# A change to a kernel

A Trainium2 kernel in raw Bass. Each change is traced through the code before it is run; then its result is given, and at the end why.

## The inputs

From the reference program:

~~~python
D_MODEL = 1024
BATCH = 1
SEQ = 256
DEPTH = 2
GRID_W = 64
CTX_LEN = 256
N_BRANCH = 3
BRANCH_W = 1024
Q_BLOCK = 128
EPS = 1e-6
ROPE_BASE = 10000.0
NEG_INF = -1e30
MLA_HEADS = 8
MLA_NOPE = 64
MLA_ROPE = 32
MLA_V = 128
MLA_Q_RANK = 384
MLA_KV_RANK = 256
DIFF_HEADS = 8
DIFF_HD = 64
DIFF_V = 2 * DIFF_HD
SWA_HEADS = 16
SWA_KV_HEADS = 4
SWA_GROUP = SWA_HEADS // SWA_KV_HEADS
SWA_HD = 64
WINDOW = 128
IN_SPLITS = (MLA_Q_RANK, MLA_KV_RANK, MLA_ROPE,
             DIFF_HEADS * 2 * DIFF_HD, DIFF_HEADS * 2 * DIFF_HD, DIFF_HEADS * DIFF_V,
             SWA_HEADS * SWA_HD, SWA_KV_HEADS * SWA_HD, SWA_KV_HEADS * SWA_HD,
             N_BRANCH * BRANCH_W, N_BRANCH * D_MODEL)
D_IN = sum(IN_SPLITS)
DEPTH_2 = 4
N_MIXERS = 3
CHUNK = 128
A_WIDTH = 2 * D_MODEL
A_GROUPS = 8
A_GROUP_DIM = A_WIDTH // A_GROUPS
HEAD_DIM = 128
B_HEADS = D_MODEL // HEAD_DIM
B_PATTERNS = ((128, 1), (512, 4), (2048, 16))
N_B_GROUPS = len(B_PATTERNS)
B_WIDTH = B_HEADS * HEAD_DIM
def setup_inputs(seed=0):
    out = dict(first_inputs(seed))
    for name, value in second_inputs(seed + 1).items():
        if name != "x":
            out[name + "_2"] = value
    return out
def setup_inputs(seed=0):
    import zlib
    import numpy as np
    out = dict(_drawn_inputs(seed))
    spreads = {}
    factors = {'b_mod': 3.304,
     'norm_g': 3.666,
     'mla_q_norm': 8.0,
     'mla_kv_norm': 8.0,
     'diff_subln': 6.383,
     'swa_sink': 8.0,
     'b_q_gain_2': 5.345,
     'b_k_gain_2': 6.35}
    for name, (base, spread) in spreads.items():
        noise = np.random.default_rng([zlib.crc32(name.encode()), seed]).standard_normal(out[name].shape)
        drawn = base * np.exp(spread * noise) if base else spread * noise
        out[name] = __import__('jax').numpy.asarray(drawn.astype(out[name].dtype))
    for name, factor in factors.items():
        out[name] = (out[name] * factor).astype(out[name].dtype)
    return out
~~~

## The kernel

This version passes the check below. Parts that the changes do not touch are left out, as marked.

~~~python
import math
from contextlib import ExitStack
import concourse.bass as bass
import numpy as np
from concourse import mybir
F32 = mybir.dt.float32
F32R = mybir.dt.float32r
ALU = mybir.AluOpType
ACT = mybir.ActivationFunctionType
AX_X = mybir.AxisListType.X
P = 128
D = 1024
KD = D // P
CTX_TILES = (0, 1)
LAT_TILES = (2, 3)
ALL_TILES = CTX_TILES + LAT_TILES
EPS = 1e-6
NEG = -1e30
QR, KVR, ROT, NOPE, MV, MH = 384, 256, 32, 64, 128, 8
# ... lines 20 to 22 left out
OFF_QC, OFF_KV, OFF_DQ, OFF_DK, OFF_DV = 0, 384, 672, 1696, 2720
# ... lines 24 to 29 left out
PART_SLOTS = 4
# ... lines 31 to 64 left out
    def up(self, name, key=None):
        self.count[name] = self.count.get(name, 0) + 1
        self.seen[name, key] = (name, self.count[name])
        return self.sem(name), 1
    def same(self, name, key, other):
        self.seen[name, key] = (other, self.count[other])
    def emptying(self, name, key, job):
        self.seen[name, key] = ("emptied", job)
    def at(self, name, key=None):
        if not self.known:
            return self.sem(name), 1
        other, value = self.known[name, key]
        if other == "emptied":
            return self.emptied(value)
        return self.sem(other), value
# ... lines 80 to 85 left out
    def filled(self, key):
        b, n = self.bank(key)
        return self.sem(f"bank{b}_filled"), n
    def emptied(self, key):
        b, n = self.bank(key)
        return self.sem(f"bank{b}_emptied"), n
    def empties(self, key):
        return self.sem(f"bank{self.bank(key)[0]}_emptied"), 1
class Unit:
    def __init__(self, kind, key, tiles, left, src, rows, col, width, **more):
        self.kind, self.key, self.tiles, self.left, self.width = kind, key, tiles, left, width
        kt = rows // P
        self.chunks = [(src, k, min(KT, kt - k), col, width) for k in range(0, kt, KT)]
        self.kt = kt
        self.more = more
        self.at = []
        self.riders = []
        self.pfirst = self.plast = None
def plan():
    steps, chunks, to_split = [], [], []
    def modulation_unit(l, j):
        return Unit("mod", ("mod", l, j), (0,), ("cond",), ("w_mod", l), D, 512 * j, 512)
    def gemm(*args, **more):
        return place(Unit(*args, **more))
    riding = [(sums, m) for sums in (modulation_unit(*lj) for lj in SUMMED) for m in range(D // (P * KT))]
    def place(u):
        u.pfirst = len(to_split)
        for n, chunk in enumerate(u.chunks):
            u.at.append(len(chunks))
            if u.kind != "mod":
                to_split.append(len(chunks))
            chunks.append(chunk)
            if u.key in CARRIERS and n % 2:
                sums, m = riding.pop(0)
                sums.at.append(len(chunks))
                u.riders.append((n, sums, m))
                chunks.append(sums.chunks[m])
        u.plast = len(to_split) - 1
        steps.append(("gemm", u, None))
        if u.riders and u.riders[-1][2] == len(u.riders[-1][1].chunks) - 1:
            steps.append(("modulation",) + u.riders[-1][1].key[1:])
        return u
    def with_turn(before):
        n = max(n for n, step in enumerate(steps) if step[0] == "gemm")
        steps[n] = ("gemm", steps[n][1], before)
    steps.append(("condition",))
    steps.append(("norm", 0, ALL_TILES))
    for l in (0, 1):
        qt = ALL_TILES if l == 0 else LAT_TILES
        w_in = ("w_in", l)
        if l == 0:
# ... lines 137 to 143 left out
            steps.append(("split_h", (2, 3)))
            place(modulation_unit(0, 3))
# ... lines 146 to 156 stand in the diff
        pend = []
        for j in range(4):
            gemm("mla_kv", ("ukv", l, j), ("keys", "ctx", "lat"), ("ckv", l), ("mla_w_ukv", l), KVR, 384 * j, 384,
# ... lines 160 to 197 left out
        for name, col, tiles in (("dq", OFF_DQ, qt), ("dk", OFF_DK, ALL_TILES)):
# ... lines 199 to 227 left out
        for j in range(2):
# ... lines 229 to 235 stand in the diff
        steps.append(("turn_h2", i, 1))
# ... lines 237 to 282 left out
                gemm("add", ("x2", i, q), LAT_TILES, ("by",), ("b_w_out_2", j), D, 512 * q, 512, j=q, by_tile=q == 0)
# ... lines 284 to 309 left out
    return CTX_TILES if t in CTX_TILES else ALL_TILES
# ... lines 311 to 314 left out
def program(nc, dram, out, known):
    ctx = ExitStack()
    with ctx:
        S = Signals(nc, ctx, known)
        steps, chunks, to_split = plan()
        units = [s[1] for s in steps if s[0] == "gemm"]
        top = [(nc.sbuf_base + 63) // 64 * 64]
        def place(name, shape, dt=F32, at=None):
            size = 4 * int(np.prod(shape[1:]))
            where = top[0] if at is None else at
            if at is None:
                top[0] += (size + 31) // 32 * 32
            return nc.alloc_sbuf_tensor_at(name, shape, dt, offset=where)
        X_AT = top[0]
        X = place("x", [P, 4, D])
        H_AT = top[0]
        HH = place("h_high", [P, KD, 512], F32R)
        HL = place("h_low", [P, KD, 512], F32R)
        RAW = place("w_raw", [P, RAW_SLOTS, KT, 512])
        WH_AT = top[0]
        WH = place("w_high_part", [P, PART_SLOTS, KT, 512], F32R)
        WL = place("w_low_part", [P, PART_SLOTS, KT, 512], F32R)
        MORE = place("w_raw_more", [P, 2 * PART_SLOTS, KT, 512], at=WH_AT)
        STG = place("stage", [P, 3072])
        PTS = place("probs_turned", [P, 1536])
        MODROW = PTS[:, 1024:1280]
        RT = place("rope_tmp", [P, 512])
        R = top[0]
        K16 = 16384
# ... lines 344 to 346 left out
        KH = place("k_high", [P, 8, 512], F32R, at=R + K16)
# ... lines 348 to 356 left out
        V = place("v", [P, 4, D], at=R + 2 * K16)
# ... lines 358 to 362 left out
        ACC_T = place("acc_turned", [P, KD, 512], at=R + 4 * K16)
        YH = place("y_high", [P, KD, 512], F32R, at=R)
        YL = place("y_low", [P, KD, 512], F32R, at=R + K16)
        MC = place("mla_c", [P, 4, QR + KVR + ROT], at=R + 3 * K16 + 20480)
        CH = place("c_high", [P, 5, 512], F32R, at=R + 3 * K16)
        CL = place("c_low", [P, 5, 512], F32R, at=R + 3 * K16 + 10240)
# ... lines 369 to 378 stand in the diff
        JUNK = place("squares_junk", [P, 2, D], at=R)
        U = place("a_u", [P, 2, 2048], at=R)
        VV = place("a_v", [P, 2, 2048], at=R + K16)
        WIDEH = place("wide_high", [P, 16, 256], F32R, at=R + 2 * K16)
# ... lines 383 to 385 left out
        WST = place("a_ws_turned", [P, 8, P], at=R + 4 * K16 + 12288)
        QTB = place("b_q_turned", [P, NBG, BH, 256], at=R)
        KTB = place("b_k_turned", [P, NBG, BH, 256], at=R + 24576)
# ... lines 389 to 393 left out
        XC = place("c_x", [P, 2, 2048], at=R)
        YC = place("c_y", [P, 2, 2048], at=R + K16)
        MT = place("c_pool_matrix", [P, 4, 384], at=R + 4 * K16)
        IDENT = place("ident", [P, P])
# ... lines 398 to 402 left out
        VCOL = place("vec_cols", [P, NVEC])
        VCOL2 = place("vec2_cols", [P, NVEC2])
        CCOL = place("cond_cols", [P, 2 * KD])
        COND = place("cond", [P, KD, 2])
        SIGC = place("cond_sigmoid", [P, KD, 2])
        UNUSED = place("table_results", [P, 32])
        MODV = place("mod_cols", [P, 2, 24, 2])
        HA = place("h_scale", [P, 2, KD, 2])
# ... lines 411 to 423 left out
        STAT = place("stats", [P, 3, 32])
# ... lines 425 to 428 left out
        banks = [ctx.enter_context(nc.psum_tensor(f"bank{b}", [P, 512], F32)) for b in range(8)]
# ... lines 430 to 434 left out
        def stage(n):
            return STG[:, 512 * (n % 4):512 * (n % 4) + 512]
# ... lines 437 to 441 left out
        def spare(n):
            return STG[:, 2048 + 512 * (n % 2):2560 + 512 * (n % 2)]
        def ps(key):
            return banks[S.bank(key)[0]]
# ... lines 446 to 470 left out
        part_of = {c: n for n, c in enumerate(to_split)}
# ... lines 472 to 493 left out
        def left_high_low(left, k, t):
            if left[0] == "h" and left[1] < 2:
                return HH[:, k, P * t:P * t + P], HL[:, k, P * t:P * t + P]
            c = P * (t - 2)
            if left[0] == "h":
                return HH[:, k, c:c + P], HL[:, k, c:c + P]
            if left[0] == "by":
                return HH[:, k, 256 + c:256 + c + P], HL[:, k, 256 + c:256 + c + P]
            if left[0] == "wide":
                return WIDEH[:, k, c:c + P], WIDEL[:, k, c:c + P]
            if left[0] == "pool":
                return WIDEH[:, 4 * left[1] + k, c:c + P], WIDEL[:, 4 * left[1] + k, c:c + P]
            s = slice(P * t, P * t + P)
            if left[0] == "c":
                return CH[:, k, s], CL[:, k, s]
# ... lines 509 to 515 stand in the diff
        def gated_sum(u, t):
            j = u.more["j"]
# ... lines 518 to 520 left out
        def by_part(part, t, half):
            return part[:, 4 * half:4 * half + 4, 256 + P * (t - 2):256 + P * (t - 2) + P]
# ... lines 523 to 530 stand in the diff
                return S.emptied(("turn", "c", left[1], k))
            if left[0] == "ckv":
                return S.emptied(("turn", "c", left[1], 3 + k))
            if left[0] == "y":
                return S.emptied(("turn", "y", left[1], left[2], k))
            if left[0] == "acc" and left[1] == 0:
                return S.at("acc_split", k)
            if left[0] == "acc":
                return S.emptied(("turn", "acc", left[1], k))
            if left[0] == "by":
                return S.emptied(("turn", "by", t, k // 4))
            if left[0] == "wide":
                return S.emptied(("turn", "wide", left[1], k // 2))
            return S.emptied(("turn", "pool", 2 * left[1] + k // 2))
# ... lines 545 to 553 stand in the diff
            return [(t, h) for t in qt for h in range(HEADS[r])]
        def by_vector(u, n):
            return u.kind == "b_qk" or (n % 2 == 1 and u.kind == "mla_q")
        def parted(u, t):
            l, cols = u.key[1], slice(P * t, P * t + P)
# ... lines 559 to 736 left out
        def _(pe):
# ... lines 738 to 743 left out
            def take(pool, key):
                b = POOL[pool][turns[pool] % len(POOL[pool])]
                turns[pool] += 1
                if uses[b]:
                    pe.wait_ge(*S.nth(f"bank{b}_emptied", uses[b]))
                uses[b] += 1
                S.use_bank(key, b, uses[b])
                return b
            def fills(b):
                return S.up(f"bank{b}_filled")
            def once(event):
                sem, value = event
                if (str(sem), value) not in waited:
                    waited.add((str(sem), value))
                    pe.wait_ge(sem, value)
            def turn_late(n, pieces):
                for piece in pieces:
                    late.append((n, piece))
            def gemm_by_tile(u):
                step = 0
                for t in u.tiles:
                    b = take("wide", (u.key, t))
                    for n, (src, k0, kt, col, width) in enumerate(u.chunks):
# ... lines 767 to 773 left out
                        for kk in range(kt):
                            k = k0 + kk
                            once(left_ready(u.left, k, t))
                            high, low = left_high_low(u.left, k, t)
                            o = banks[b][:, 0:width]
                            wh, wl = WH[:, slot, kk, 0:width], WL[:, slot, kk, 0:width]
                            pe.matmul(o, high, wh, start=(k == 0), stop=False)
                            pe.matmul(o, high, wl, start=False, stop=False)
                            mm = pe.matmul(o, low, wh, start=False, stop=(k == u.kt - 1))
                        if n == len(u.chunks) - 1:
                            mm.then_inc(*fills(b))
                            if t == u.tiles[-1]:
# ... lines 786 to 795 stand in the diff
                    for n in range(len(u.chunks)):
# ... lines 797 to 908 left out
            def turn(key, parts, pool="turn", after=()):
                for event in after:
                    once(S.at(*event))
                b = take(pool, key)
                for src, col in parts:
                    p, m = src.shape
                    mm = pe.transpose(banks[b][0:m, col:col + p], src, IDENT[0:p, 0:p])
                mm.then_inc(*fills(b))
# ... lines 917 to 938 left out
            def sum_up(l, j):
# ... lines 940 to 946 left out
                mm.then_inc(*fills(b))
            def select(l, j, pool):
# ... lines 949 to 951 left out
                for f in range(4):
                    mm = pe.matmul(banks[b][:, 2 * f:2 * f + 2], MODROW[0:98, P * (f % 2):P * (f % 2) + P],
                                   SEL[0:98, f // 2, :], start=True, stop=True)
                mm.then_inc(*fills(b))
            def norm(l, tiles):
                pass
# ... lines 958 to 965 stand in the diff
                turn_late(1 if half else 2, [(("turn", "h2", i, k // 2),
                               [(X[:, t, P * kk:P * kk + P], 256 * (kk - k) + P * (t - 2))
# ... lines 968 to 970 left out
            def mla_norm(l, part, tiles):
                pass
            def turn_c(l, part, tiles):
                turn_late(3 if part == "kv" else 0,
                          [(("turn", "c", l, k), [(MC[:, t, P * k:P * k + P], P * t) for t in tiles], "turn4",
                            [("c_normed", (l, part))]) for k in C_PIECES[part]])
                if part == "kv":
                    rot = slice(QR + KVR - NOPE, QR + KVR + ROT)
                    turn_late(3, [(("turn", "rot", l), [(MC[:, t, rot], P * t) for t in tiles], "turn4",
                                   [("k_rot", l)])])
# ... lines 981 to 1217 left out
            def c_pool(q):
# ... lines 1219 to 1221 left out
                for h in range(2):
                    b = take("turn4", ("turn", "pool", 2 * q + h))
                    for n in range(2):
# ... lines 1225 to 1228 left out
                        mm = pe.matmul(o[:, P:256], XC[:, 1, c:c + P], MT[:, q, 256:384], start=False, stop=True)
                    mm.then_inc(*fills(b))
            def store():
# ... lines 1232 to 1238 stand in the diff
                        turn_acc=turn_acc, b_first=b_first,
# ... lines 1240 to 1245 left out
        def _(act):
# ... lines 1247 to 1259 left out
            def prepare(upto):
                while prepared[0] < min(upto, len(to_split)):
                    n = prepared[0]
                    c = to_split[n]
                    _, _, kt, _, width = chunks[c]
                    raw, landed = landing(c)
                    act.wait_ge(*landed)
                    act.wait_ge(*S.at("w_used", to_split[n - PART_SLOTS] if n >= PART_SLOTS else last_in_part[n]))
                    nc.scalar.activation(WH[:, n % PART_SLOTS, 0:kt, 0:width], raw[:, 0:kt, 0:width],
                                         ACT.Copy).then_inc(*S.up("w_high", c))
                    prepared[0] += 1
            def take_spare():
                n = spares[0]
                spares[0] += 1
                if n >= 2:
                    act.wait_ge(*S.nth("spare_read", n - 1))
                return spare(n)
            def gemm(u, turned):
                if turned and turns_inside(u):
                    prepare(u.plast + PART_SLOTS - 1)
                    turn_qk(turned)
                    turned = None
                if u.kind == "mod":
                    if u.key[2] == 3:
                        prepare(1)
                    take_modulation(u.key)
# ... lines 1286 to 1291 stand in the diff
                    if turned:
                        turn_piece(turned, n)
                if turned:
                    for n in range(len(u.tiles), len(turned.tiles)):
                        turn_piece(turned, n)
                if u.key in before_norm:
                    prepare(u.plast + PART_SLOTS + 1)
                if u.key[0] == "z" and u.key[2:] == (0, 0):
                    load_table(ACT.Exp)
# ... lines 1301 to 1313 left out
            def take_out(u, t):
                w = u.width
                for key in ((u.key, t),):
                    src = ps(key)
                    if u.kind == "update":
                        l, j = u.more["l"], u.more["j"]
                        cols = slice(512 * j, 512 * j + 512)
                        if j == 1 and t == u.tiles[0]:
                            load_table(ACT.Sqrt)
# ... lines 1323 to 1331 stand in the diff
                    if u.kind in ("rope", "swa_k") and t in LAT_TILES:
# ... lines 1333 to 1338 left out
                    if u.kind == "mla_c":
                        off = u.more["off"]
                        nc.scalar.copy(MC[:, t, off:off + w], src[:, 0:w]).then_inc(*S.empties(key))
# ... lines 1342 to 1430 left out
            def norm(l, tiles):
                if l == 0:
# ... lines 1433 to 1436 left out
                    last.then_inc(*S.up("squares", 0))
                for t in tiles if l > 1 else ():
# ... lines 1439 to 1443 left out
                    last = nc.scalar.activation(JUNK[:, t - 2, :], X[:, t, :], ACT.Square, accum_out=STAT[:, 0, t:t + 1])
                if l > 1:
                    last.then_inc(*S.up("squares", l))
# ... lines 1447 to 1474 stand in the diff
                    if k % 4 == 0:
                        act.wait_ge(*S.at("h_affine", (0, k // 4)))
                    dst = take_spare()
                    if k % 4 != 2:
                        act.wait_ge(*S.filled(key))
                        for s in range(2):
                            cols = slice(256 * s, 256 * s + 256)
                            last = nc.scalar.activation(dst[:, cols] if k % 2 else HH[:, k, cols], ps(key)[:, cols],
                                                        ACT.Identity, scale=HA[:, 0, k, s:s + 1],
                                                        bias=MODV[:, 0, k, s:s + 1])
                        if k % 4 == 0:
                            last.then_inc(*S.up("turned_high", key))
# ... lines 1487 to 1532 left out
                    high(("turn", "rot", l), KH[NOPE:MQ, 0, :], ps(("turn", "rot", l))[NOPE:MQ, :])
# ... lines 1534 to 1621 left out
            def turn_y(l, r, qt):
                a = P * qt[0]
                for k in range(KD):
# ... lines 1625 to 1627 left out
                    col = VEC["subln"] + l
                    high(key, YH[:, k, a:512], ps(key)[:, a:512], scale=VCOL[:, col:col + 1] if r == 1 else None)
            def turn_acc(l, qt, half):
                if half == 0:
                    prepare(by_key[("t", l, 2, 1)].pfirst + 1 + PART_SLOTS)
                a = P * qt[0]
                for k in range(4 * half, 4 * half + 4):
# ... lines 1635 to 1641 stand in the diff
                load_table(ACT.Exp)
# ... lines 1643 to 1722 left out
            def store():
                pass
# ... lines 1725 to 1731 stand in the diff
                        turn_acc=turn_acc, b_first=b_first,
# ... lines 1733 to 1738 left out
        def _(dve):
# ... lines 1740 to 1748 left out
            def prepare(upto):
                while prepared[0] < min(upto, len(to_split)):
                    c = to_split[prepared[0]]
                    _, _, kt, _, width = chunks[c]
                    dve.wait_ge(*S.at("w_high", c))
                    s = prepared[0] % PART_SLOTS
                    raw, _ = landing(c)
                    if prepared[0] < PART_SLOTS:
                        dve.wait_ge(*S.at("w_used", last_in_part[PART_SLOTS + prepared[0]]))
                    v.tensor_tensor(WL[:, s, 0:kt, 0:width], raw[:, 0:kt, 0:width],
                                    WH[:, s, 0:kt, 0:width].bitcast(F32), ALU.subtract).then_inc(*S.up("w_low", c))
                    prepared[0] += 1
                    if c in carried:
                        add_modulation(*carried[c])
# ... lines 1763 to 1811 left out
            def gemm(u, turned):
                if turned and turns_inside(u):
                    prepare(u.plast + PART_SLOTS - 1)
# ... lines 1815 to 1820 stand in the diff
                    take_out(u, t)
                    if turned:
                        turn_piece(turned, n)
                if turned:
                    for n in range(len(u.tiles), len(turned.tiles)):
                        turn_piece(turned, n)
                if u.key in before_norm:
                    prepare(u.plast + PART_SLOTS + 1)
            def take_out(u, t):
                for key in ((u.key, t),):
# ... lines 1831 to 1917 left out
                    elif kind == "update":
# ... lines 1919 to 1921 left out
                        dve.wait_ge(*S.emptied(("gate", l, s, j)))
                        if l == 0:
                            dve.wait_ge(S.sem(f"x{t}_back"), 16)
                        v.tensor_tensor(halves(RT[:, :]), halves(src[:, :]), gate(l, s, j),
                                        ALU.mult).then_inc(*S.empties(key))
# ... lines 1927 to 1933 stand in the diff
                        v.tensor_tensor(X[:, t, cols], X[:, t, cols], src[:, :], ALU.add).then_inc(*S.empties(key))
                        S.emptying("x_updated", (2 + u.key[1], t, j), key)
                    elif kind == "a_v":
                        spares[0] += 1
                        dve.wait_ge(*S.emptied(key))
                        v.memset(CC[:, 0, 0:1], 0.0).then_inc(*S.up("spare_read", key))
                        dve.wait_ge(*S.at("spare_read", key))
# ... lines 1941 to 2017 left out
            def modulation(l, j):
# ... lines 2019 to 2030 left out
                for half in range(2) if l == 0 else ():
                    if j == half + 2:
                        a = VEC["norm_g"] + 4 * half
                        g = VCOL[:, a:a + 4].unsqueeze(2).to_broadcast([P, 4, 2])
                        v.scalar_tensor_tensor(out=HA[:, 0, 4 * half:4 * half + 4, :],
                                               in0=MODV[:, 0, KD + 4 * half:KD + 4 * half + 4, :], scalar=1.0, in1=g,
                                               op0=ALU.add, op1=ALU.mult).then_inc(*S.up("h_affine", (0, half)))
                if l and all((l, q) in modulated for q in range(4)) and ("h", l) not in modulated:
                    modulated.add(("h", l))
                    g = VCOL[:, VEC["norm_g"] + KD * l:VEC["norm_g"] + KD * l + KD].unsqueeze(2).to_broadcast([P, KD, 2])
                    v.scalar_tensor_tensor(out=HA[:, l, :, :], in0=MODV[:, l, KD:2 * KD, :], scalar=1.0, in1=g,
                                           op0=ALU.add, op1=ALU.mult).then_inc(*S.up("h_affine", l))
# ... lines 2043 to 2049 stand in the diff
                dve.wait_ge(*S.at("deviation", l))
                link(v.reciprocal(STAT[:, 2, a:b], STAT[:, 1, a:b]))
# ... lines 2052 to 2058 stand in the diff
                            v.tensor_scalar(XN[:, t, cols], X[:, t, cols], STAT[:, 2, t:t + 1], None,
                                            ALU.mult).then_inc(*S.up("normed", (l, t, half)))
                else:
                    if l == 2:
                        ins = v.tensor_tensor(RSTD[:, :], RSTD[:, :], STAT[:, 2, 2:4], ALU.mult)
                    else:
# ... lines 2065 to 2093 stand in the diff
                    dst = spare(spares[0] + k - which[0])
                    if k >= 2:
                        dve.wait_ge(*S.at("spare_read", ("turn", "h", 0, k - 2)))
                    dve.wait_ge(*S.filled(key))
                    if k % 4 == 0:
                        dve.wait_ge(*S.at("turned_high", key))
                    for s in range(2):
                        ins = v.tensor_scalar(dst[:, 256 * s:256 * s + 256], ps(key)[:, 256 * s:256 * s + 256],
                                              HA[:, 0, k, s:s + 1], MODV[:, 0, k, s:s + 1], ALU.mult, ALU.add)
                    ins.then_inc(*S.empties(key))
                if which[0] % 4 == 0:
                    dve.wait_ge(*S.at("h_affine", (0, which[0] // 4)))
# ... lines 2106 to 2284 left out
            def turn_y(l, r, qt):
                a = P * qt[0]
                for k in range(KD):
# ... lines 2288 to 2290 left out
                    col = VEC["subln"] + l
                    low(key, YL[:, k, a:512], ps(key)[:, a:512], YH[:, k, a:512],
                        scale=VCOL[:, col:col + 1] if r == 1 else None)
            def turn_acc(l, qt, half):
# ... lines 2295 to 2297 left out
                for k in range(4 * half, 4 * half + 4):
                    key = ("turn", "acc", l, k)
                    if l == 0:
                        dve.wait_ge(*S.at("turned_high", key))
                        v.tensor_tensor(AL[:, k, :], ACC_T[:, k, :], AH[:, k, :].bitcast(F32),
                                        ALU.subtract).then_inc(*S.up("acc_split", k))
                        continue
                    low(key, AL[:, k, a:512], ps(key)[:, a:512], AH[:, k, a:512])
            def gates(l, kinds):
                pass
# ... lines 2308 to 2433 left out
            def store():
# ... lines 2435 to 2441 stand in the diff
                        turn_acc=turn_acc, b_first=b_first,
# ... lines 2443 to 2495 left out
    _, known = built(None)
    nc, _ = built(known)
    r = _run(nc, [arrays], core_ids=[0])
    return r.results[0]["out_0_dram"]
~~~

## The check

Each version is built for the chip and then run in the instruction-level simulator with its race detector on. The run must end, and the outputs must be finite and agree with the reference within bounds. A version can fail by a data race, a semaphore race, a deadlock, NaN or inf, wrong values, a read of memory that it has not written, or a refusal by the build. The simulator fills memory that was never written with NaN and refuses most reads of bytes that still belong to an earlier tile. The race detector takes semaphore waits and drains, with what follows from them, as order. Queue order serves between TensorE's matmuls and transposes, except in the row-tile case below; on another engine it does not order a compute instruction's write after an earlier compute instruction's read, whatever the distance. It also counts as data races, when nothing orders them, two engines on one PSUM bank and 32-partition quadrant, reads included; two matmuls from different row tiles of one tiling mode into one bank and quadrant; and two Pool instructions in which different Q7 cores both read or both write the same 16 partitions, the cores being counted from each operand's start partition. A wait on an engine's compute instruction covers its earlier compute instructions. Most reads of SBUF or PSUM bytes last written under another tensor's name are refused, padding included.

## Change 1, to the kernel above

~~~diff
--- before.py
+++ after.py
@@ -146,11 +146,7 @@
             steps.append(("modulation", 0, 1))
             steps.append(("modulation", 0, 3))
             steps.append(("split_h", (4, 5, 6, 7)))
-        else:
-            steps.append(("norm", l, ALL_TILES))
-            steps.append(("turn_h", l, 0))
-            steps.append(("turn_h", l, 1))
-        gemm("mla_c", ("kvc", l), ALL_TILES, ("h", l), w_in, D, OFF_KV, KVR + ROT, off=QR)
+        gemm("mla_c", ("kvc", l), ALL_TILES, ("h", l), w_in, D, OFF_KV, KVR + ROT, off=QR, by_side=l == 1)
         steps.append(("mla_norm", l, "kv", ALL_TILES))
         steps.append(("turn_c", l, "kv", ALL_TILES))
         gemm("mla_c", ("qc", l), qt, ("h", l), w_in, D, OFF_QC, QR, off=0)
@@ -229,7 +225,12 @@
             if j and l:
                 steps.append(("mask_spatial", 0))
                 steps.append(("turn_h2", 0, 0))
-            gemm("update", ("o", l, j), qt, ("acc", l), ("w_out", l), D, 512 * j, 512, j=j, l=l)
+            renewing = j == 1 and l == 0
+            if renewing:
+                steps.append(("renew_ctx",))
+            gemm("update", ("o", l, j), qt, ("acc", l), ("w_out", l), D, 512 * j, 512, j=j, l=l, by_tile=renewing)
+            if renewing:
+                steps.append(("renew_lat",))
     for i in range(4):
         kind, j = i % 3, i // 3
         lay = ("h", 2 + i)
@@ -369,10 +370,11 @@
         XN = place("x_normed", [P, 4, D], at=R + 3 * K16)
         G = place("g", [P, 4, D], at=R + 2 * K16)
         G_T = place("g_turned", [P, KD, 512], at=R + 2 * K16)
-        GATE = place("gate", [P, 2, D], at=H_AT)
+        XN1 = place("x_normed_1", [P, 4, D], at=R + K16)
         GATE_LAT = place("gate_lat", [P, KD, 512], at=H_AT)
         SUMS_X = place("mod_sums_by_x", [P, 2, 512], at=X_AT)
         SUMS_V = place("mod_sums_by_v", [P, 2, 512], at=R + 2 * K16 + 3 * K16 // 4)
+        AH_G = place("acc_high_by_g", [P, KD, 512], F32R, at=R + 2 * K16)
         AH = place("acc_high", [P, KD, 512], F32R, at=H_AT + K16)
         AL = place("acc_low", [P, KD, 512], F32R, at=R + 3 * K16)
         JUNK4 = place("update_junk", [P, 4, D], at=R)
@@ -509,7 +511,7 @@
             if left[0] == "ckv":
                 return CH[:, 3 + k, s], CL[:, 3 + k, s]
             if left[0] == "acc":
-                return AH[:, k, s], AL[:, k, s]
+                return (AH if left[1] else AH_G)[:, k, s], AL[:, k, s]
             return YH[:, k, s], YL[:, k, s]
         def left_all(left, k):
             return (HH[:, k, :], HL[:, k, :]) if left[0] == "h" else (YH[:, k, :], YL[:, k, :])
@@ -523,8 +525,10 @@
         def left_ready(left, k, t=None):
             if left[0] == "cond":
                 return S.at("cond")
-            if left[0] == "h" and left[1] < 2:
-                return S.at("spare_read", ("turn", "h", left[1], k))
+            if left[0] == "h" and left[1] == 0:
+                return S.at("spare_read", ("turn", "h", 0, k))
+            if left[0] == "h" and left[1] == 1:
+                return S.at("spare_read", ("turn", "hs", (0 if t in CTX_TILES else 4) + k // 2))
             if left[0] == "h":
                 return S.emptied(("turn", "h2", left[1] - 2, k // 2))
             if left[0] == "c":
@@ -545,9 +549,12 @@
         def gate(l, s, j):
             if l:
                 return GATE_LAT[:, 2 * j:2 * j + 2, 256:512]
-            return GATE[:, s, 512 * j:512 * j + 512].rearrange("p (a c) -> p a c", a=2)
+            return halves(stage(0) if (s, j) == (1, 1) else PTS[:, 1024 * s + 512 * j:1024 * s + 512 * j + 512])
         def halves(a):
             return a.rearrange("p (a c) -> p a c", a=2)
+        def side_piece(p):
+            s, k = p // 4, 2 * (p % 4)
+            return s, k, HH[:, k:k + 2, 256 * s:256 * s + 256], HL[:, k:k + 2, 256 * s:256 * s + 256]
         def squares(t):
             return QT[:, :, P * t:P * t + P]
         def items(l, r, qt):
@@ -786,10 +793,44 @@
                                 S.same("w_used", c, f"bank{b}_filled")
                         elif t == u.tiles[-1]:
                             mm.then_inc(*S.up("w_used", c))
+            def gemm_by_side(u):
+                open_banks = {}
+                step = 0
+                for side in (CTX_TILES, LAT_TILES):
+                    for n, (src, k0, kt, col, width) in enumerate(u.chunks):
+                        while late and late[0][0] <= step:
+                            turn(*late.pop(0)[1])
+                        step += 1
+                        c = u.at[n]
+                        if side == CTX_TILES:
+                            pe.wait_ge(*S.at("w_low", c))
+                        slot = part_of[c] % PART_SLOTS
+                        for t in side:
+                            if n == 0:
+                                open_banks[t] = take("wide", (u.key, t))
+                            b = open_banks[t]
+                            for kk in range(kt):
+                                k = k0 + kk
+                                once(left_ready(u.left, k, t))
+                                high, low = left_high_low(u.left, k, t)
+                                o = banks[b][:, 0:width]
+                                wh, wl = WH[:, slot, kk, 0:width], WL[:, slot, kk, 0:width]
+                                pe.matmul(o, high, wh, start=(k == 0), stop=False)
+                                pe.matmul(o, high, wl, start=False, stop=False)
+                                mm = pe.matmul(o, low, wh, start=False, stop=(k == u.kt - 1))
+                            if n == len(u.chunks) - 1:
+                                mm.then_inc(*fills(b))
+                                if t == u.tiles[-1]:
+                                    S.same("w_used", c, f"bank{b}_filled")
+                            elif t == u.tiles[-1]:
+                                mm.then_inc(*S.up("w_used", c))
             def gemm(u, turned):
                 open_banks = {}
                 if u.more.get("by_tile"):
                     gemm_by_tile(u)
+                    return
+                if u.more.get("by_side"):
+                    gemm_by_side(u)
                     return
                 if u.kind == "mod":
                     j = u.key[2]
@@ -958,8 +999,18 @@
             def h_piece(l, k, pool="turn4"):
                 return (("turn", "h", l, k), [(XN[:, t, P * k:P * k + P], P * t) for t in ALL_TILES], pool,
                         [("normed_ctx" if t in CTX_TILES else "normed", (l, t, k // 4)) for t in ALL_TILES])
-            def turn_h(l, half):
-                turn_late(half, [h_piece(l, k) for k in range(4 * half, 4 * half + 4)])
+            def renewed(p):
+                s, k, _, _ = side_piece(p)
+                tiles = LAT_TILES if s else CTX_TILES
+                return (("turn", "hs", p), [(XN1[:, t, P * (k + q):P * (k + q) + P], 256 * q + P * (t % 2))
+                                            for q in range(2) for t in tiles], "turn4",
+                        [("renewed_odd" if t % 2 else "renewed_even", (t, k // 4)) for t in tiles])
+            def renew_ctx():
+                for n, p in ((12, 0), (12, 1), (13, 2), (13, 3)):
+                    turn_late(n, [renewed(p)])
+            def renew_lat():
+                for n, p in ((3, 4), (3, 5), (4, 6), (4, 7)):
+                    turn_late(n, [renewed(p)])
             def split_h(which):
                 pass
             def turn_h2(i, half):
@@ -1232,7 +1283,7 @@
                 pass
             todo = dict(gemm=gemm, vectors=vectors, condition=condition, modulation=modulation, norm=norm, small=small,
                         lambda_sums=lambda_sums,
-                        turn_h=turn_h, split_h=split_h, turn_h2=turn_h2, mla_norm=mla_norm, turn_c=turn_c,
+                        renew_ctx=renew_ctx, renew_lat=renew_lat, split_h=split_h, turn_h2=turn_h2, mla_norm=mla_norm, turn_c=turn_c,
                         turn_qk=turn_qk,
                         attend_first=attend_first, attend=attend, head_norm=head_norm, turn_y=turn_y,
                         head_squares=head_squares,
@@ -1286,6 +1337,9 @@
                     if u.key[2] == 3:
                         prepare(2)
                     return
+                if u.key == ("o", 0, 1):
+                    renew(u)
+                    return
                 prepare(u.plast + PART_SLOTS)
                 for n, t in enumerate(u.tiles):
                     take_out(u, t)
@@ -1323,9 +1377,11 @@
                         act.wait_ge(*S.at("x_updated", (l, t, j)))
                         last = nc.scalar.activation(JUNK4[:, t, cols], X[:, t, cols], ACT.Square,
                                                     accum_out=STAT[:, 0, 4 * j + t:4 * j + t + 1])
-                        if j == 1 and t == u.tiles[-1]:
-                            last.then_inc(*S.up("squares", 1 if l == 0 else "final"))
+                        if l and j == 1 and t == u.tiles[-1]:
+                            last.then_inc(*S.up("squares", "final"))
                             prepare(u.plast + PART_SLOTS + 1)
+                        if l == 0 and j == 1 and t % 2:
+                            last.then_inc(*S.up("squares", (1, t // 2)))
                         continue
                     if u.kind in ("add", "branch", "c_g"):
                         continue
@@ -1447,28 +1503,59 @@
                 act.wait_ge(*S.at("variance", l))
                 a, b = tiles[0], tiles[-1] + 1
                 nc.scalar.activation(STAT[:, 1, a:b], STAT[:, 1, a:b], ACT.Sqrt).then_inc(*S.up("deviation", l))
-                if l < 2:
+                if l == 0:
                     act.wait_ge(*S.at("x_inverse", l))
                     for half in range(2):
                         cols = slice(512 * half, 512 * half + 512)
                         for t in CTX_TILES:
                             nc.scalar.activation(XN[:, t, cols], X[:, t, cols], ACT.Copy,
                                                  scale=STAT[:, 2, t:t + 1]).then_inc(*S.up("normed_ctx", (l, t, half)))
-            def turn_h(l, half):
-                for k in range(KD) if half else ():
-                    key = ("turn", "h", l, k)
-                    if k == 0:
-                        act.wait_ge(*S.at("h_affine", l))
-                    dst = take_spare()
-                    if k % 2 == 0:
-                        act.wait_ge(*S.filled(key))
-                        for s in range(2):
-                            last = nc.scalar.activation(dst[:, 256 * s:256 * s + 256],
-                                                        ps(key)[:, 256 * s:256 * s + 256], ACT.Identity,
-                                                        scale=HA[:, l, k, s:s + 1], bias=MODV[:, l, k, s:s + 1])
-                        last.then_inc(*S.empties(key))
-                    act.wait_ge(*S.emptied(key))
-                    nc.scalar.activation(HH[:, k, :], dst, ACT.Copy).then_inc(*S.up("turned_high", key))
+            def renew_ctx():
+                pass
+            def renew_lat():
+                pass
+            def renew(u):
+                kvc = by_key["kvc", 1].pfirst
+                prepare(u.plast + 1)
+                for t in CTX_TILES:
+                    take_out(u, t)
+                normalise(0)
+                act.wait_ge(*S.at("h_affine", 1))
+                renew_piece(0)
+                renew_piece(1)
+                take_out(u, 2)
+                prepare(kvc + 1)
+                renew_piece(2)
+                prepare(kvc + 2)
+                renew_piece(3)
+                prepare(kvc + 4)
+                take_out(u, 3)
+                normalise(1)
+                for p in range(4, 8):
+                    renew_piece(p)
+            def normalise(s):
+                t = 2 * s
+                act.wait_ge(*S.at("variance", (1, s)))
+                nc.scalar.activation(STAT[:, 1, t:t + 2], STAT[:, 1, t:t + 2],
+                                     ACT.Sqrt).then_inc(*S.up("deviation", (1, s)))
+                act.wait_ge(*S.at("x_inverse", (1, s)))
+                for half in range(2):
+                    cols = slice(512 * half, 512 * half + 512)
+                    nc.scalar.activation(XN1[:, t, cols], X[:, t, cols], ACT.Copy,
+                                         scale=STAT[:, 2, t:t + 1]).then_inc(*S.up("renewed_even", (t, half)))
+            def renew_piece(p):
+                key = ("turn", "hs", p)
+                s, k, hi, _ = side_piece(p)
+                dst = take_spare()
+                if p % 2 == 0:
+                    act.wait_ge(*S.filled(key))
+                    for q in range(2):
+                        last = nc.scalar.activation(dst[:, 256 * q:256 * q + 256],
+                                                    ps(key)[:, 256 * q:256 * q + 256], ACT.Identity,
+                                                    scale=HA[:, 1, k + q, s:s + 1], bias=MODV[:, 1, k + q, s:s + 1])
+                    last.then_inc(*S.empties(key))
+                act.wait_ge(*S.emptied(key))
+                nc.scalar.activation(hi, halves(dst), ACT.Copy).then_inc(*S.up("turned_high", key))
             def split_h(which):
                 for k in which:
                     key = ("turn", "h", 0, k)
@@ -1635,7 +1722,8 @@
                     key = ("turn", "acc", l, k)
                     if l == 0:
                         act.wait_ge(*S.at("acc_summed", (0, 2, k % 4, half)))
-                        nc.scalar.activation(AH[:, k, :], ACC_T[:, k, :], ACT.Copy).then_inc(*S.up("turned_high", key))
+                        nc.scalar.activation(AH_G[:, k, :], ACC_T[:, k, :],
+                                             ACT.Copy).then_inc(*S.up("turned_high", key))
                         continue
                     high(key, AH[:, k, a:512], ps(key)[:, a:512])
             def b_first():
@@ -1725,7 +1813,7 @@
             by_key = {u.key: u for u in units}
             todo = dict(gemm=gemm, vectors=vectors, condition=condition, modulation=modulation, norm=norm, small=small,
                         lambda_sums=lambda_sums,
-                        turn_h=turn_h, split_h=split_h, turn_h2=turn_h2, mla_norm=mla_norm, turn_c=turn_c,
+                        renew_ctx=renew_ctx, renew_lat=renew_lat, split_h=split_h, turn_h2=turn_h2, mla_norm=mla_norm, turn_c=turn_c,
                         turn_qk=turn_qk,
                         attend_first=attend_first, attend=attend, head_norm=head_norm, turn_y=turn_y,
                         head_squares=head_squares,
@@ -1815,6 +1903,9 @@
                     turn_qk(turned)
                     turned = None
                 if u.kind == "mod":
+                    return
+                if u.key == ("o", 0, 1):
+                    renew(u)
                     return
                 prepare(u.plast + PART_SLOTS)
                 for n, t in enumerate(u.tiles):
@@ -1927,7 +2018,7 @@
                         dve.wait_ge(*S.emptied(key))
                         link(v.tensor_tensor(X[:, t, cols], X[:, t, cols], RT[:, :], ALU.add))
                         S.same("x_updated", (l, t, j), "vector_step")
-                        if j == 1 and t == u.tiles[-1]:
+                        if l and j == 1 and t == u.tiles[-1]:
                             prepare(u.plast + PART_SLOTS + 1)
                     elif kind == "add":
                         dve.wait_ge(*S.filled(key))
@@ -2043,7 +2134,7 @@
             def deviation(l, tiles):
                 a, b = tiles[0], tiles[-1] + 1
                 dve.wait_ge(*S.at("squares", l))
-                if l in (1, "final"):
+                if l not in range(6):
                     link(v.tensor_tensor(STAT[:, 0, a:b], STAT[:, 0, a:b], STAT[:, 0, 4 + a:4 + b], ALU.add))
                 v.tensor_scalar(STAT[:, 1, a:b], STAT[:, 0, a:b], 1.0 / D, EPS, ALU.mult,
                                 ALU.add).then_inc(*S.up("variance", l))
@@ -2052,7 +2143,7 @@
                 S.same("x_inverse", l, "vector_step")
             def norm(l, tiles):
                 deviation(l, tiles)
-                if l < 2:
+                if l == 0:
                     for half in range(2):
                         cols = slice(512 * half, 512 * half + 512)
                         for t in LAT_TILES:
@@ -2065,29 +2156,62 @@
                         ins = v.tensor_copy(RSTD[:, :], STAT[:, 2, 2:4])
                     ins.then_inc(*S.up("rstd", l))
                     dve.wait_ge(*S.at("rstd", l))
-            def turn_h(l, half):
-                if half == 0:
-                    return
-                def affine(k):
-                    key = ("turn", "h", l, k)
-                    n = spares[0] + k
-                    if n >= 2 and k >= 2:
-                        dve.wait_ge(*S.at("spare_read", ("turn", "h", l, k - 2)))
+            def renew_ctx():
+                pass
+            def renew_lat():
+                pass
+            def renew(u):
+                kvc = by_key["kvc", 1].pfirst
+                first_spare = spares[0]
+                spares[0] += 8
+                def normalise(s):
+                    t = 2 * s + 1
+                    deviation((1, s), (2 * s, 2 * s + 1))
+                    for half in range(2):
+                        cols = slice(512 * half, 512 * half + 512)
+                        v.tensor_scalar(XN1[:, t, cols], X[:, t, cols], STAT[:, 2, t:t + 1], None,
+                                        ALU.mult).then_inc(*S.up("renewed_odd", (t, half)))
+                def affine(p):
+                    key = ("turn", "hs", p)
+                    s, k, _, _ = side_piece(p)
+                    dst = spare(first_spare + p)
+                    if p >= 2:
+                        dve.wait_ge(*S.at("spare_read", ("turn", "hs", p - 2)))
                     dve.wait_ge(*S.filled(key))
-                    for s in range(2):
-                        ins = v.tensor_scalar(spare(n)[:, 256 * s:256 * s + 256], ps(key)[:, 256 * s:256 * s + 256],
-                                              HA[:, l, k, s:s + 1], MODV[:, l, k, s:s + 1], ALU.mult, ALU.add)
+                    for q in range(2):
+                        ins = v.tensor_scalar(dst[:, 256 * q:256 * q + 256], ps(key)[:, 256 * q:256 * q + 256],
+                                              HA[:, 1, k + q, s:s + 1], MODV[:, 1, k + q, s:s + 1], ALU.mult, ALU.add)
                     ins.then_inc(*S.empties(key))
-                dve.wait_ge(*S.at("h_affine", l))
+                def piece_low(p):
+                    key = ("turn", "hs", p)
+                    _, _, hi, lo = side_piece(p)
+                    dve.wait_ge(*S.at("turned_high", key))
+                    v.tensor_tensor(lo, halves(spare(first_spare + p)), hi.bitcast(F32),
+                                    ALU.subtract).then_inc(*S.up("spare_read", key))
+                prepare(u.plast + 1)
+                for t in CTX_TILES:
+                    take_out(u, t)
+                normalise(0)
+                take_out(u, 2)
+                dve.wait_ge(*S.at("h_affine", 1))
                 affine(1)
-                for k in range(KD):
-                    key = ("turn", "h", l, k)
-                    dve.wait_ge(*S.at("turned_high", key))
-                    v.tensor_tensor(HL[:, k, :], spare(spares[0] + k), HH[:, k, :].bitcast(F32),
-                                    ALU.subtract).then_inc(*S.up("spare_read", key))
-                    if k % 2 and k + 2 < KD:
-                        affine(k + 2)
-                spares[0] += KD
+                piece_low(0)
+                piece_low(1)
+                prepare(kvc + 1)
+                affine(3)
+                piece_low(2)
+                prepare(kvc + 2)
+                piece_low(3)
+                prepare(kvc + 3)
+                take_out(u, 3)
+                prepare(kvc + 4)
+                normalise(1)
+                affine(5)
+                piece_low(4)
+                piece_low(5)
+                affine(7)
+                piece_low(6)
+                piece_low(7)
             def split_h(which):
                 def affine(k):
                     key = ("turn", "h", 0, k)
@@ -2435,7 +2559,7 @@
                 pass
             todo = dict(gemm=gemm, vectors=vectors, condition=condition, modulation=modulation, norm=norm, small=small,
                         lambda_sums=lambda_sums,
-                        turn_h=turn_h, split_h=split_h, turn_h2=turn_h2, mla_norm=mla_norm, turn_c=turn_c,
+                        renew_ctx=renew_ctx, renew_lat=renew_lat, split_h=split_h, turn_h2=turn_h2, mla_norm=mla_norm, turn_c=turn_c,
                         turn_qk=turn_qk,
                         attend_first=attend_first, attend=attend, head_norm=head_norm, turn_y=turn_y,
                         head_squares=head_squares,
~~~

### Trace

1. Hunks in order.
   - Plan, layer 1: `norm`/`turn_h` are dropped and `kvc` gets `by_side`.
   - Plan, `("o", 0, 1)`: `renew_ctx` before, `by_tile`, `renew_lat` after.
   - Placement: `GATE` is removed; `XN1` is at R+16K and `AH_G` at R+32K.
   - `left_high_low`: layer 0 "acc" reads `AH_G`.
   - `left_ready`: layer 1 "h" keys become `("turn","hs",p)`.
   - `gate`: layer 0 gates go to `PTS` thirds and `stage(0)`. `side_piece` is new.
   - PE: `gemm_by_side`, `renewed`, `renew_ctx`, `renew_lat`.
   - ACT: `renew`, `normalise`, `renew_piece`, squares per side, `AH_G` write.
   - DVE: `renew`, the `deviation` test, `prepare` limited to layer 1 in the update.
   - Four-way `todo` entries are renamed.

2. Placement. `XN1` is 4·1024·4 = 16384 bytes, R+16384 to R+32768. `JUNK4` is R to R+16384 and does not touch it. `AH_G` is R+32768 to R+49152, and `AL` starts at R+49152. `ACC_T` starts at R+65536. During the update, `JUNK4`, `XN1`, `AH_G` and `AL` sit side by side. The old `XN` at R+48K would have covered `AL`, still read by tile 3, so the new name matters. Nothing grows `top[0]`.

3. Does `AH_G[:, k]` overwrite a `G_T` row still in use? Both have shape [P, 8, 512] at the same address, so only row k is touched. ACT runs `act.wait_ge(*S.at("acc_summed", (0, 2, k % 4, half)))` first, the sum that consumes the last branch's gate for that row. The body of `gated_sum` is left out; that it reads row k is taken from the key. `ACC_T` is read as before, and DVE's subtract waits `turned_high`.

4. The gates. Slices: (0,0) is PTS 0:512, (0,1) is 512:1024, (1,0) is 1024:1536, (1,1) is STG 0:512. All four fit and are distinct. `spare(n)` is STG 2048:3072, so renewal does not touch (1,1). `MODROW` is PTS 1024:1280, inside gate (1,0). Is a `select` still to come once gate (1,0) is written? The lines that write the gates, and those that place the last carriers, are left out. Nothing printed shows a clash; this stays the residual doubt.

5. HH and HL. The old gates at `H_AT` and `AH` at `H_AT`+16K would have lain under the new h, and both have moved for layer 0. ACT writes `hi` only after `S.filled(key)` or `S.emptied(key)` of an hs turn. PE issues that turn after all layer 0 matmuls reading h, and matmuls complete in program order per the Trainium skill (TensorE page). DVE's `lo` write follows `turned_high`. No race there.

6. PE schedule of `("o",0,1)`. With four chunks per D rows (KT = 2, the size at which step 12 is tile 3's first), steps 0-3 are tile 0, 4-7 tile 1, 8-11 tile 2, 12-15 tile 3. Late entries (12, p0), (12, p1) come after tile 2 is filled, and (13, p2), (13, p3) after tile 3's chunk 0. The popping lines of `gemm_by_tile` are left out; its `step = 0` and the same loop in `gemm_by_side` agree.

7. Deadlock, first side. DVE: tiles 0 and 1 out, `deviation((1,0))` waits `squares (1,0)`. ACT gives it at `t % 2` with t = 1, so 1 // 2 = 0. DVE ups `variance`; ACT does the root; DVE takes reciprocals; both write their tile of `XN1`. PE's p0 waits `renewed_even (0,0)` and `renewed_odd (1,0)`. DVE's `take_out(u, 2)` needs tile 2, which PE fills before p0. Then `affine(1)` empties p1; ACT, standing in `renew_piece(1)` at `S.emptied`, goes on to tile 2's squares. No cycle.

8. Deadlock, weights. ACT `prepare(kvc + 1)` waits `w_used` of chunk 0 of `o`, which fires at step 12, after p0 and p1 only. `renew_piece(2)` needs `spare_read` of p0: DVE's `piece_low(0)` stands before DVE's own `prepare(kvc + 1)`. DVE's `affine(3)` needs `w_high` of kvc+0, which ACT made before piece 2. DVE `prepare(kvc + 2)` needs ACT's second, made before `renew_piece(3)`; that needs `affine(3)`, already passed. ACT `prepare(kvc + 4)` waits for tile 3 filled, which waits for p2, p3 turned, needing `XN1` half 1, long written. It closes.

9. Second side. DVE takes tile 3, ACT squares it and ups `(1, 1)` (3 // 2 = 1), both normalise. PE runs kvc context chunks 0-2, then p4, p5 at step 3, chunk 3, then p6, p7 at step 4. These can reuse only hs banks already emptied by pieces 0 to 3. Context reads wait `spare_read` hs0..3, all ahead on DVE. All four weight chunks stay resident because `w_used` is raised only for `t == u.tiles[-1]`, on the latent side. ACT and DVE reach later `prepare` calls only after piece 7.

10. Spares. ACT takes n, waiting `spare_read` number n-1, the read of spare n-2. DVE uses `first_spare + p` and adds 8; ACT takes eight. `affine(3)` waits `spare_read` of p1, which follows ACT's `turned_high`. `affine(1)` has no such wait: is its write ordered after DVE's older read of that slot? DVE has since passed `link` waits on `vector_step` in `take_out` and `deviation`, and a wait on an engine's compute instruction covers its earlier compute instructions. Ordered.

11. Values. p = 5: s = 1, k = 2; turned columns 256q + 128(t%2), so q = 1, t = 3 gives 384. `halves(dst)` puts it at HH[:, 3, 256+128], which is P·3. Scale `HA[:, 1, k+q, s]` matches row and side. `left_ready` with t None takes 4 + k//2, the later piece, and so covers the context one. `deviation` with a tuple key is not in `range(6)`, so STAT columns t and 4+t are added, for a:b = 0:2 and 2:4.

12. Same-engine hazards. DVE reads `STAT[:, 2, t]` after the linked reciprocal; ACT after `x_inverse`. ACT's read of `dst` in an even piece follows its own `S.emptied` wait. `hi` is an F32R write by an activation, and DVE reads it through `bitcast(F32)`. `by_key` in the DVE body is defined on unprinted lines, if there; ACT's copy is printed.

13. XN1 reuse. Its bytes held `YL`/`KH`; their PE readers precede tile filling in queue order. Later `KH` writes follow turns issued after all hs turns. MC for kvc starts at R+69632, over `ACC_T`, which was consumed before the update.

14. Weighing: no fault is found on the printed lines. The riskiest new access is HH/HL being rewritten while the update is still running. It is closed by `act.wait_ge(*S.filled(key))` on turns behind all layer 0 h matmuls, with `AH_G` and the moved gates leaving those bytes free. The residual risk is gate (1,0) over `MODROW`, or gate (1,1) over `stage(0)`, whose other users are unseen. The forecast is a pass.

Verdict before the run: it passes the check (chance of passing: 77 in 100).

### Result

The version read memory that it had not written, or went out of bounds.

~~~text
RuntimeError: Attempt to read data for sbuf tensor acc_high_88 (id: 45) accessed memory that's potentially conflicting with
  - h_low_51 (line 328, 
~~~

## Trying a fix

The message refuses a read of `acc_high_88` (id 45), the tensor `AH`, because its bytes conflict with `h_low_51`, the tensor `HL`; line 328 belongs to `h_low`, and the rest is cut. `HL` starts 16384 bytes after `H_AT`, exactly where `AH` is placed. In layer 0 ACT's `turn_acc` used to write `AH` before DVE read it. The change sends ACT's write to `AH_G`, and `left_high_low` follows, but DVE's `turn_acc` still subtracts `AH[:, k, :].bitcast(F32)`. Its wait on `turned_high` therefore covers another tensor, and the bytes still hold layer 0's `HL`. Step 3 checked the wait and not the operand. DVE has to read `AH_G`, since moving the write back would put it under the new h. The printed layer 1 uses of `AH` are consistent.

~~~diff
--- before.py
+++ after.py
@@ -2424,5 +2424,5 @@
                     if l == 0:
                         dve.wait_ge(*S.at("turned_high", key))
-                        v.tensor_tensor(AL[:, k, :], ACC_T[:, k, :], AH[:, k, :].bitcast(F32),
+                        v.tensor_tensor(AL[:, k, :], ACC_T[:, k, :], AH_G[:, k, :].bitcast(F32),
                                         ALU.subtract).then_inc(*S.up("acc_split", k))
                         continue
~~~

DVE now subtracts the row that ACT wrote just before `turned_high`, and `acc_split` still orders PE behind both. Shape, offsets inside the tensor and semaphore counts are unchanged, and no space is added. The early stop may have hidden a fault in what follows: gate (1,0) over `MODROW`, gate (1,1) in `stage(0)`, or the new renewal by sides. Their traced waits close, so a pass is the likelier end. Chance of passing: 80 in 100.

The patched version passed the check.

The pass confirms that the one operand was the whole fault the check met. It does not prove the gates' new places or the renewal by sides in general, since no run tested those hunks alone, and the patched version was not run on a chip. The patch cures the fault, adds no wait and gives up no part of the change. No other printed layer 0 use of `AH` remains.

## Why change 1 failed

The deciding rule is the check's: most reads of SBUF or PSUM bytes last written under another tensor's name are refused, DVE's read of `AH` here among them. Before the change, ACT's write to `AH[:, k, :]` ahead of the same wait protected the subtract.

By the code a chip would be harmed too (not run): `AL` would hold `ACC_T` minus stale low parts of h, so high plus low would no longer give the accumulated value.

The trace in hindsight. Step 3 went wrong. It covered the moved buffer with "`ACC_T` is read as before, and DVE's subtract waits `turned_high`": the wait was checked, the subtract's third operand was not. Step 5 then took it that `AH` had moved for layer 0, and step 14 rested on that. Listing every use of `AH` under layer 0 would have given ACT's write (changed), PE's read (changed) and DVE's read (in no hunk).

Step 1 also miscounts: the `todo` entries are renamed in three places, for PE, ACT and DVE, not four. The doubt about the gates in step 4 is not what the first run reported, and the patched version passed with the gates where the change put them.

To carry over. When a change moves a buffer to a new name for one layer, list every printed use of the old name on each engine and check that its operand moved too. A wait that still succeeds only shows that some write finished, not that it went to the bytes being read.
